# A change to a kernel

A Trainium2 kernel in Tile. Each change is traced through the code before it is run; then its result is given, and at the end why.

## The inputs

From the reference program:

~~~python
D_MODEL = 1024
BATCH = 1
SEQ = 256
DEPTH = 2
DEC_BATCH = 8
DEC_SEQ = 1
PAST_LEN = 256
PAGE_SIZE = 128
HEAD_DIM = D_MODEL // 16
HEADS_PER_GROUP = 4
ATTN_GROUPS = ((128, 1), (512, 4), (2048, 16))
N_GROUPS = len(ATTN_GROUPS)
N_HEADS = N_GROUPS * HEADS_PER_GROUP
ATTN_WIDTH = N_HEADS * HEAD_DIM
POOL_WINDOWS = (2, 4, 8, 16)
POOL_WIDTH = D_MODEL // 4
POOL_GROUP_DIM = POOL_WIDTH // len(POOL_WINDOWS)
POOL_STATE = max(POOL_WINDOWS) - 1
D_FF = ((8 * D_MODEL // 3 + 127) // 128) * 128
N_MOD = 9
IN_WIDTH = 3 * ATTN_WIDTH + POOL_WIDTH + 2 * D_MODEL
EPS = 1e-6
kernel_name = "hybrid_dilated_pool_decoder_step"
_drawn_inputs = setup_inputs
def setup_inputs(seed: int = 0) -> dict:
    key = jax.random.key(seed)
    ks = jax.random.split(key, 32)
    f32 = jnp.float32
    def nrm(k, shape, s):
        return jax.random.normal(k, shape, f32) * s
    def cshape(w):
        return (DEPTH, DEC_BATCH, min(w, PAST_LEN), HEADS_PER_GROUP, HEAD_DIM)
    w0, w1, w2 = ATTN_GROUPS[0][0], ATTN_GROUPS[1][0], ATTN_GROUPS[2][0]
    return {
        'x_prompt': nrm(ks[0], (BATCH, SEQ, D_MODEL), 1.0),
        'x_sample': nrm(ks[1], (DEC_BATCH, DEC_SEQ, D_MODEL), 1.0),
        'cache_k_g0': nrm(ks[2], cshape(w0), 1.0),
        'cache_v_g0': nrm(ks[3], cshape(w0), 1.0),
        'cache_k_g1': nrm(ks[4], cshape(w1), 1.0),
        'cache_v_g1': nrm(ks[5], cshape(w1), 1.0),
        'cache_k_g2': nrm(ks[6], cshape(w2), 1.0),
        'cache_v_g2': nrm(ks[7], cshape(w2), 1.0),
        'state_pool': nrm(ks[8], (DEPTH, DEC_BATCH, POOL_STATE, POOL_WIDTH), 1.0),
        'c_prompt': nrm(ks[9], (BATCH, D_MODEL), 1.0),
        'c_sample': nrm(ks[10], (DEC_BATCH, D_MODEL), 1.0),
        'w_ada': nrm(ks[11], (DEPTH, D_MODEL, N_MOD * D_MODEL), 0.5 * D_MODEL ** -0.5),
        'b_ada': nrm(ks[12], (DEPTH, N_MOD * D_MODEL), 0.02),
        'norm_g': 1.0 + nrm(ks[13], (DEPTH, 3, D_MODEL), 0.02),
        'ffn_w1': nrm(ks[14], (DEPTH, 2, D_MODEL, 2 * D_FF), D_MODEL ** -0.5),
        'ffn_w2': nrm(ks[15], (DEPTH, 2, D_FF, D_MODEL), D_FF ** -0.5),
        'w_in': nrm(ks[16], (DEPTH, D_MODEL, IN_WIDTH), D_MODEL ** -0.5),
        'q_norm_g': 1.0 + nrm(ks[17], (DEPTH, HEAD_DIM), 0.02),
        'k_norm_g': 1.0 + nrm(ks[18], (DEPTH, HEAD_DIM), 0.02),
        'w_oa': nrm(ks[19], (DEPTH, ATTN_WIDTH, D_MODEL), ATTN_WIDTH ** -0.5),
        'pool_w': nrm(ks[20], (DEPTH, len(POOL_WINDOWS), POOL_GROUP_DIM, POOL_GROUP_DIM), POOL_GROUP_DIM ** -0.5),
        'pool_scale': 1.0 + nrm(ks[21], (DEPTH, POOL_WIDTH), 0.02),
        'w_op': nrm(ks[22], (DEPTH, POOL_WIDTH, D_MODEL), POOL_WIDTH ** -0.5),
        'w_out': nrm(ks[23], (DEPTH, D_MODEL, D_MODEL), D_MODEL ** -0.5),
    }
def setup_inputs(seed=0):
    import zlib
    import numpy as np
    out = dict(_drawn_inputs(seed))
    spreads = {}
    factors = {'norm_g': 2.829, 'q_norm_g': 48.531, 'k_norm_g': 8.665, 'pool_scale': 8.0}
    for name, (base, spread) in spreads.items():
        noise = np.random.default_rng([zlib.crc32(name.encode()), seed]).standard_normal(out[name].shape)
        drawn = base * np.exp(spread * noise) if base else spread * noise
        out[name] = __import__('jax').numpy.asarray(drawn.astype(out[name].dtype))
    for name, factor in factors.items():
        out[name] = (out[name] * factor).astype(out[name].dtype)
    return out
~~~

## The kernel

This version passes the check below. Parts that the changes do not touch are left out, as marked.

~~~python
import heapq
from contextlib import ExitStack
import concourse.bass as bass
import concourse.tile as tile
from concourse import mybir
from concourse._compat import with_exitstack
F32 = mybir.dt.float32
F32R = mybir.dt.float32r
I32 = mybir.dt.int32
AF = mybir.ActivationFunctionType
OP = mybir.AluOpType
AX = mybir.AxisListType
PSUM = bass.MemoryType.PSUM
P = 128
D = 1024
KC = 8
FF = 2816
FC = 22
NP = 256
NS = 8
NT = NP + NS
DEPTH = 2
EPS = 1e-6
SEGS = ((0, 32), (32, 16), (48, 4))
PIECES = (([(0, 0, 13)], 0, 13), ([(0, 0, 13)], 13, 13), ([(0, 0, 6), (1, 6, 7)], 26, 13),
          ([(1, 0, 9), (2, 9, 4)], 39, 13))
ADA_RUNS = ((18, 6), (0, 6), (8, 6), (8, 6), (0, 6))
ADA_AT = ((2, 4, 6, 7, 9, 10, 12, 13, 15, 16, 18, 19, 21, 22, 24, 25, 27, 28), (),
          (61, 63, 65, 67, 69, 71, 73, 75), (95, 98, 101, 104, 107, 110, 113, 116), ())
FIRST = ((0, 4), (4, 6), (6, 8))
FIRST_LOADS = (("a", 0), ("w", 0), ("a", 1), ("w", 1), ("w", 2), ("a", 2), ("w", 3))
WARM = ((512, 14), (264, 10), (256, 10), (128, 10), (384, 8), (512, 6))
FIRST_ORDER = (("warm", 8), ("use", 0, 1), ("use", 0, 0), ("warm", 12), ("norm", 0), ("use", 1, 1),
               ("split", 0), ("warm", 3), ("use", 1, 0), ("warm", 1), ("norm", 1), ("mm", 0, 0), ("split", 1),
               ("warm", 3), ("split", 2), ("mm", 1, 0), ("mm", 0, 1), ("use", 2, 1), ("mm", 0, 2),
               ("use", 2, 0), ("mm", 1, 1), ("mm", 1, 2), ("norm", 2), ("mm", 2, 0), ("mm", 2, 2),
               ("mm", 2, 1), ("split", 3))
SLOPES = [2.0 ** (-8.0 * h / 12) for h in range(1, 13)]
C_DIST = 0
C_BO = C_DIST + 3 * 256
C_CNT = C_BO + 36
C_I2 = C_CNT + 2 * 16
C_FM = C_I2 + 64
C_G = C_FM + 2
C_PM = C_G + 16
C_BLK = C_PM + 2
C_NEG = C_BLK + 128
C_SB = C_NEG + 128
C_IW = C_SB + 55
C_LM = C_IW + 2
C_N = C_LM + 1
F_ID = 0
F_C = F_ID + 128
F_N = F_C + KC * 32
R_B = 0
R_G = R_B + DEPTH * 72
R_QG = R_G + DEPTH * 24
R_KG = R_QG + DEPTH
R_PS = R_KG + DEPTH
R_N = R_PS + DEPTH * 2
class Clock:
    LATENCY = 0.35
    def __init__(self):
        self.t, self.n, self.tasks = 0.0, 0, []
        self.free_at = {}
    def free(self, what):
        while self.free_at.get(what, 0.0) > self.t:
            yield min(self.free_at[what] - self.t, 0.3)
    def hold(self, what, eng=None):
        self.free_at[what] = eng.t + self.LATENCY if eng else 1e9
    def spawn(self, gen, delay=0.0):
        self.n += 1
        heapq.heappush(self.tasks, (self.t + delay, self.n, gen))
    def run(self, until):
        while self.tasks and self.tasks[0][0] <= until:
            _, n, gen = heapq.heappop(self.tasks)
            d = next(gen, None)
            if d is not None:
                heapq.heappush(self.tasks, (self.t + d, n, gen))
    def tick(self, dt):
        self.t += dt
        self.run(self.t)
    def drain(self):
        while self.tasks:
            self.t = max(self.t, self.tasks[0][0])
            self.run(self.t)
class Engine:
    def __init__(self, eng, clock, fixed, each):
        self.eng, self.clock, self.fixed, self.each, self.t = eng, clock, fixed, each, 0.0
    def __getattr__(self, name):
        f = getattr(self.eng, name)
        def emit(*a, **k):
            n = 1
            for d in (a[1] if name == "tensor_reduce" else a[0]).shape[1:]:
                n *= d
            self.t = max(self.t, self.clock.t + 0.2) + self.fixed + self.each * n
            return f(*a, **k)
        return emit
    def done(self):
        return max(0.0, self.t - self.clock.t) + Clock.LATENCY
class Weights:
    RAW, HI, LO = 3, 4, 4
    def __init__(self, nc, act, vec, src, extra, raw_pool, hi_pool, lo_pool, on_tile):
        self.nc, self.A, self.V = nc, act, vec
        self.rp, self.hp, self.lp = raw_pool, hi_pool, lo_pool
        self.on_tile, self.bufs = on_tile, self.HI
        self.src, self.slot, self.tiles = [], [], src.shape[0]
        for t in range(src.shape[0]):
            self.src += extra.get(t, [])
            self.slot.append(len(self.src))
            self.src.append(src[t])
        self.n = len(self.src)
        self.raw, self.hi, self.lo = {}, {}, {}
        self.loaded = self.high = self.low = self.seen = 0
    def load_to(self, n):
        while self.loaded < min(n, self.n):
            t = self.rp.tile([P, 16 * 128], F32, name="wraw")
            self.nc.sync.dma_start(t, self.src[self.loaded])
            self.raw[self.loaded] = t
            self.loaded += 1
    def half(self, i):
        return self.raw[self.slot[i // 2]][:, (i % 2) * 1024:(i % 2) * 1024 + 1024]
    def high_to(self, n):
        while self.high < min(n, 2 * self.tiles):
            i = self.high
            self.load_to(self.slot[i // 2] + 1)
            self.hi[i] = self.hp.tile([P, 1024], F32R, name="whi", bufs=self.bufs)
            self.A.copy(self.hi[i], self.half(i))
            self.high += 1
    def low_to(self, n):
        while self.low < min(n, 4 * self.tiles):
            i, c = self.low // 2, self.low % 2 * 512
            self.high_to(i + 1)
            if c == 0:
                self.lo[i] = self.lp.tile([P, 1024], F32R, name="wlo", bufs=self.bufs)
            self.V.tensor_tensor(self.lo[i][:, c:c + 512], self.half(i)[:, c:c + 512],
                                         self.hi[i][:, c:c + 512].bitcast(F32), op=OP.subtract)
            self.low += 1
    def get(self, b, ahead=True):
        t, i = b // 16, b // 8
        if ahead:
            while self.seen <= t:
                self.on_tile(self.seen)
                self.seen += 1
            self.high_to(i + self.HI)
            self.low_to(b // 4 + 2 * self.LO - 2)
            self.load_to(self.slot[t] + self.RAW)
        c = (b % 8) * 128
        return self.hi[i][:, c:c + 128], self.lo[i][:, c:c + 128]
@with_exitstack
def decoder_step_kernel(ctx: ExitStack, tc: tile.TileContext, wts, ada0, ada, xin, first_in, consts_in, sel_in,
# ... lines 152 to 154 left out
    pool = lambda name, bufs, **kw: ctx.enter_context(tc.tile_pool(name=name, bufs=bufs, **kw))
    cst = pool("cst", 1)
    modp = pool("modp", 2)
    hp = pool("hp", 1)
    rawp = pool("rawp", Weights.RAW)
    hip = pool("hip", Weights.HI)
    lop = pool("lop", Weights.LO)
    adap = pool("adap", 2)
    sml = pool("sml", 2)
    ps_mm = pool("ps_mm", 3, space=PSUM)
    ps_ada = pool("ps_ada", 1, space=PSUM)
    ps_sc = pool("ps_sc", 2, space=PSUM)
    ps_tr = pool("ps_tr", 1, space=PSUM)
    ps_oo = pool("ps_oo", 1, space=PSUM)
    ctx.enter_context(tc.manual_schedule())
    clock = Clock()
    V = Engine(nc.vector, clock, 0.12, 1.04e-3)
    A = Engine(nc.scalar, clock, 0.15, 0.86e-3)
    G = Engine(nc.gpsimd, clock, 0.15, 2.2e-3)
    fc = cst.tile([P, F_N], F32, name="fc")
    nc.scalar.dma_start(fc, first_in)
    par = cst.tile([P, R_N], F32, name="par")
    nc.scalar.dma_start(par, params_in)
    x = cst.tile([P, KC, NT], F32, name="x")
    cc = cst.tile([P, C_N], F32, name="cc")
    hs = cst.tile([P, 12, P], F32R, name="hs")
    nc.gpsimd.dma_start(hs, sel_in)
    ident = fc[:, F_ID:F_ID + 128]
    ones_d = cst.tile([P, P], F32, name="ones_d")
    G.memset(ones_d, 1.0 / D)
    sc_t = fc[:, F_C:F_C + KC * 32].rearrange("p (k t) -> p k t", t=32)
    A.activation(sc_t, sc_t, AF.Silu)
    qg8 = cst.tile([P, DEPTH], F32, name="qg8")
    cst1 = ones_d[:, 0:1]
    acc = cst.tile([P, 288], F32, name="acc")
    G.memset(acc[:, NT:288], 1.0)
    mods = [modp.tile([P, 9, KC, 9], F32, name="mods") for _ in range(DEPTH)]
    ada_order = [(l, k, q) for l in range(DEPTH) for k in range(9) for q in range(4)][8:]
    in_stream, in_fill = [], []
# ... lines 194 to 198 left out
    def ada_src(l, k, q):
        return ada[(l * 9 + k) * 4 + q - 8]
    def ada_load(n, pool_, tag, bufs):
        for _ in range(n):
            if in_fill:
                a = in_fill.pop(0)
                t = pool_.tile([P, 2, 4, 256], F32, name="araw", tag=tag, bufs=bufs)
                nc.sync.dma_start(t, ada_src(*a).rearrange("p (k c n) -> p k c n", k=2, c=4))
                ada_raw.append((a, t))
    def ada_acc_tile(q, ps_pool, tag):
        if q == 0:
            ada_acc["pa"] = ps_pool.tile([P, 256], F32, name="pa", tag=tag)
        return ada_acc["pa"]
    def ada_use(n, ps_pool, tag):
        done = []
        for _ in range(min(n, len(ada_raw))):
            (l, k, q), t = ada_raw.pop(0)
            pa = ada_acc_tile(q, ps_pool, tag)
            for r in range(2):
                for c in range(4):
                    nc.tensor.matmul(pa[32 * c:32 * c + 32], sc_t[:, 2 * q + r], t[:, r, c],
                                     start=(q + r == 0), stop=(q == 3 and r == 1), tile_position=(0, 32 * c))
            clock.t += 0.93
            if q == 3:
                done.append((l, k, 0, KC, pa))
        return done
    def ada_extra(s_, a):
        ada_raw.insert(0, (a, W.raw.pop(s_).rearrange("p (k c n) -> p k c n", k=2, c=4)))
        done = ada_use(1, ps_ada, "pa")
        yield 1.5
        for d in done:
            ada_finish(*d)
    def ada_steps(l, k, m0, m1, pa):
        n = m1 - m0
        tt = sml.tile([P, KC, 32], F32, name="tt", bufs=1)
        V.transpose(tt[:, 0:n].rearrange("p m t -> p (m t)"), pa)
        yield
        dst = mods[l][:, k, m0:m1]
        b = par[:, R_B + l * 72 + k * 8 + m0:R_B + l * 72 + k * 8 + m1]
        V.tensor_tensor(dst, tt[:, 0:n, 0:9], b.unsqueeze(2).to_broadcast([P, n, 9]), op=OP.add)
        yield
        if k % 3 == 1:
            g = par[:, R_G + l * 24 + (k // 3) * 8 + m0:R_G + l * 24 + (k // 3) * 8 + m1]
            V.scalar_tensor_tensor(dst, dst, 1.0, g.unsqueeze(2).to_broadcast([P, n, 9]),
                                           op0=OP.add, op1=OP.mult)
        elif k % 3 == 2:
            V.tensor_scalar(dst, dst, 0.5, None, op0=OP.mult)
    def ada_finish(*args):
        for _ in ada_steps(*args):
            pass
    class Filler:
        def __init__(self, pool_):
            self.pool, self.n, self.step, self.done = pool_, 0, 0, []
            now["fill"] = self
        def load(self):
            if self.n < 2:
                ada_load(1, adap, "araw", 2)
            else:
                ada_load(1, self.pool, "ax", 4)
            self.n += 1
        def use(self):
            self.step += 1
            self.done += ada_use(2, ps_sc, "sc") if self.step < 3 else ada_use(2, ps_ada, "pa")
        def finish(self):
            while self.done:
                ada_finish(*self.done.pop(0))
    now = {}
    copies = []
    for kv in range(2):
        copies.append((og0[kv], cg0[kv]))
        for src, dst in ((cg1, og1), (cg2, og2)):
            for i in range(4):
                copies.append((dst[kv, :, 2 * i:2 * i + 2], src[kv, :, 2 * i:2 * i + 2]))
    copies.append((opool, cpool))
    FILL_AT = {8, 11, 14, 17, 20, 23, 36, 40, 52, 54, 55, 56, 79, 81, 83, 85, 87, 89}
    COPY_AT = ({77, 79, 81}, {25, 27, 29} | set(range(60, 92, 2)))
    def on_tile(t):
        l, u = divmod(t, wts.shape[0] // DEPTH)
        for n, a in enumerate(at_tile.get(t, [])):
            clock.spawn(ada_extra(W.slot[t + 1] - len(at_tile[t]) + n, a), 2.5)
        if u in FILL_AT and "fill" in now:
            now["fill"].load()
        if t == 1:
            nc.sync.dma_start(cc, consts_in)
        if u in COPY_AT[l] and copies:
            o, i = copies.pop(0)
            nc.sync.dma_start(o, i)
    at_tile = {}
    for run, ts in zip(in_stream, ADA_AT):
        for n, t in zip(run, ts):
            at_tile.setdefault(t, []).append(n)
    W = Weights(nc, A, V, wts, {t + 1: [ada_src(*n) for n in v] for t, v in at_tile.items()}, rawp, hip, lop, on_tile)
    def rsqrt(v, y, t, a, side=iter(())):
        V.tensor_scalar(t, v.bitcast(I32), 1, None, op0=OP.logical_shift_right)
        next(side, None)
        V.tensor_scalar(y.bitcast(I32), t, -1.0, 1595932665.0, op0=OP.mult, op1=OP.add)
        next(side, None)
        V.scalar_tensor_tensor(a, y, -0.703952253, y, op0=OP.mult, op1=OP.mult)
        next(side, None)
        V.tensor_tensor(a, a, v, op=OP.mult)
        next(side, None)
        V.scalar_tensor_tensor(y, a, 0.703952253 * 2.38924456, y, op0=OP.add, op1=OP.mult)
        next(side, None)
        V.tensor_tensor(a, y, y, op=OP.mult)
        next(side, None)
        V.tensor_tensor(a, a, v, op=OP.mult)
        next(side, None)
        V.scalar_tensor_tensor(a, a, -10.0 / 3.0, a, op0=OP.add, op1=OP.mult)
        next(side, None)
        V.scalar_tensor_tensor(y, a, 5.0, y, op0=OP.add, op1=OP.mult)
    def sumsq(m):
        if m == 0:
            A.activation(acc[:, 0:NT], x[:, 0], AF.Square)
            return
        sq = sml.tile([P, NT], F32, name="sq", bufs=4)
        A.activation(sq, x[:, m], AF.Square)
        yield 0.0 if m == KC - 1 else A.done()
        V.scalar_tensor_tensor(acc[:, 0:NT], acc[:, 0:NT], EPS * D / P if m == KC - 1 else 0.0, sq,
                                       op0=OP.add, op1=OP.add)
    def rms(side=iter(())):
        ps = ps_oo.tile([P, 288], F32, name="oo")
        nc.tensor.matmul(ps, ones_d, acc, start=True, stop=True)
        vt = sml.tile([P, 9, 32], F32, name="vt", bufs=1)
        next(side, None)
        V.transpose(vt.rearrange("p b r -> p (b r)"), ps)
        return vt
    def rms_rows(vt, side=iter(())):
        y = sml.tile([P, 9], F32, name="ny")
        rsqrt(vt[:, :, 0], y, sml.tile([P, 9], I32, name="nt"), sml.tile([P, 9], F32, name="na"), side)
        rb = sml.tile([P, 9, 32], F32, name="rb", bufs=1)
        rb = rb.rearrange("p b r -> p (b r)")
        V.transpose(rb, y.unsqueeze(2).to_broadcast([P, 9, 32]))
        return rb
    def h_samples(l, i, m0, m1):
        md = mods[l]
        n = m1 - m0
        hs = sml.tile([P, KC, NS], F32, name="hs")[:, 0:n]
        sh = md[:, 3 * i, m0:m1, 1:9]
        V.tensor_tensor(hs, x[:, m0:m1, NP:NT], md[:, 3 * i + 1, m0:m1, 1:9], op=OP.mult)
        rb, hi, lo = yield
        h, lw = hi[:, m0:m1, NP:NT], lo[:, m0:m1, NP:NT]
        V.tensor_tensor(hs, hs, rb[:, NP:NT].unsqueeze(1).to_broadcast([P, n, NS]), op=OP.mult)
        yield
        V.tensor_tensor(h, hs, sh, op=OP.add)
        yield
        V.tensor_tensor(hs, hs, sh, op=OP.add)
        V.tensor_tensor(lw, hs, h.bitcast(F32), op=OP.subtract)
    def h_scale(l, i, m, rb, t):
        V.scalar_tensor_tensor(t, x[:, m, 0:NP], mods[l][:, 3 * i + 1, m, 0:1], rb[:, 0:NP],
                                       op0=OP.mult, op1=OP.mult)
    def h_shift(l, i, m, hi, t):
        A.activation(hi[:, m, 0:NP], t, AF.Identity, bias=mods[l][:, 3 * i, m, 0:1])
    def h_low(l, i, m, hi, lo, t):
        V.scalar_tensor_tensor(lo[:, m, 0:NP], t, mods[l][:, 3 * i, m, 0:1],
                                       hi[:, m, 0:NP].bitcast(F32), op0=OP.add, op1=OP.subtract)
    def new_h():
        return hp.tile([P, KC, NT], F32R, name="h_hi"), hp.tile([P, KC, NT], F32R, name="h_lo")
    def norm_mod(l, i, pool_, fill):
        fill.use()
        smp = h_samples(l, i, 0, KC)
        def before():
            if fill.done and fill.done[0][1] == 3 * i + 1:
                yield from ada_steps(*fill.done.pop(0))
            yield
            next(smp)
        side = before()
        vt = rms(side)
        fill.use()
        fill.use()
        rb = rms_rows(vt, side)
        hi, lo = new_h()
        smp.send((rb, hi, lo))
        ts = []
        for m in range(KC):
            ts.append(pool_.tile([P, NP], F32, name="ht", tag="ft", bufs=8))
            h_scale(l, i, m, rb, ts[m])
            h_shift(l, i, m, hi, ts[m])
            if m == 0:
                next(smp)
        next(smp, None)
        for m in range(KC):
            h_low(l, i, m, hi, lo, ts[m])
        fill.finish()
        return hi, lo
    def block(ps, b, ah, first, ahead=True):
        wh, wl = W.get(b, ahead)
        nc.tensor.matmul(ps, wh, ah, start=first, stop=False)
        nc.tensor.matmul(ps, wl, ah, start=False, stop=False)
        return wh
    def mm(ps, b, ops):
        n = len(ops)
        for k, (ah, al) in enumerate(ops):
            wh = block(ps, b + k, ah, k == 0)
            nc.tensor.matmul(ps, wh, al, start=False, stop=(k == n - 1))
            clock.tick(0.342)
        return b + n
    def mm_late(chunks, ops):
        n = len(ops)
        held = []
        for k, (ah, al) in enumerate(ops):
            for ps, b in chunks:
                held.append((k, ps, block(ps, b + k, ah, k == 0), al))
        for k, ps, wh, al in held:
            nc.tensor.matmul(ps, wh, al, start=False, stop=(k == n - 1))
        clock.tick(0.34 * n * len(chunks))
        return chunks[-1][1] + n
    def act_table(f):
        t = sml.tile([P, 1], F32, name="tab")
        A.activation(t, cst1, f)
    def acc_tile():
        return ps_mm.tile([P, NT], F32, name="mm")
    def residual(l, k, m, ps):
        g = mods[l][:, k, m]
        t = sml.tile([P, NS], F32, name="rs")
        V.scalar_tensor_tensor(x[:, m, 0:NP], ps[:, 0:NP], g[:, 0:1], x[:, m, 0:NP],
                                       op0=OP.mult, op1=OP.add)
        V.tensor_tensor(t, ps[:, NP:NT], g[:, 1:9], op=OP.mult)
        V.tensor_tensor(x[:, m, NP:NT], x[:, m, NP:NT], t, op=OP.add)
        if not (l == DEPTH - 1 and k == 8):
            clock.spawn(sumsq(m), 0.0 if m == KC - 1 else 0.8)
            clock.run(clock.t)
    def ffn(l, i, b, h, nxt):
        hh, hl = h
        with tc.tile_pool(name="ffn", bufs=1) as fp:
            ah = fp.tile([P, FC, NT], F32R, name="ah")
            al = fp.tile([P, FC, NT], F32R, name="al")
            fill = Filler(fp)
            if not nxt:
                del now["fill"]
            ops = [(hh[:, k], hl[:, k]) for k in range(KC)]
            ready = []
            if l + i == 0:
                ready, b = b, 2 * KC * len(b)
            def gated(c, pg, pu, s, a):
                A.activation(s, pg, AF.Silu)
                V.tensor_tensor(a, s, pu, op=OP.mult)
                yield V.done()
                A.copy(ah[:, c], a)
                yield A.done()
                V.tensor_tensor(al[:, c], a, ah[:, c].bitcast(F32), op=OP.subtract)
            for c in range(FC):
                if c < len(ready):
                    pg, pu = ready[c]
                else:
                    pg, pu = acc_tile(), acc_tile()
                if c < len(ready):
                    pass
                elif c == 0:
                    b = mm_late([(pg, b), (pu, b + KC)], ops)
                else:
                    b = mm(pg, b, ops)
                    b = mm(pu, b, ops)
                s = fp.tile([P, NT], F32, name="fsi", tag="ft", bufs=8)
                a = fp.tile([P, NT], F32, name="fa", tag="ft", bufs=8)
                clock.spawn(gated(c, pg, pu, s, a))
                clock.run(clock.t)
            ops = [(ah[:, k], al[:, k]) for k in range(FC)]
            for m in range(KC):
                py = acc_tile()
                b = mm(py, b, ops)
                residual(l, 3 * i + 2, m, py)
                if not nxt:
                    nc.sync.dma_start(yout[:, m], x[:, m])
            if nxt:
                h = norm_mod(*nxt, fp, fill)
        return b, h
    def mixer(l, b, h):
        hh, hl = h
        mp = ctx.enter_context(ExitStack())
        mp_ = mp.enter_context(tc.tile_pool(name="mix", bufs=1))
        ax = ExitStack()
        at = ax.enter_context(tc.tile_pool(name="att", bufs=1))
        hops = [(hh[:, k], hl[:, k]) for k in range(KC)]
        fill = Filler(None)
        tg = mp_.tile([P, 16, NT], F32, name="tg")
        oh = mp_.tile([P, 6, NT], F32R, name="oh")
        ol = mp_.tile([P, 6, NT], F32R, name="ol")
        ph = mp_.tile([P, 2, NT], F32R, name="ph")
        pl = mp_.tile([P, 2, NT], F32R, name="pl")
        rows = at.tile([P, 14, NT], F32, name="rows")
        qn = tg[:, 10:16]
        n16 = 16 + NP
        sqkv = at.tile([P, 9, 64], F32, name="sqkv")
        yq = at.tile([P, NT], F32, name="yq", tag="z")
        def kv_load(src, i):
            _, s0, n = PIECES[i]
            t = at.tile([P, n * 64], F32, name="kv", bufs=2)
            nc.sync.dma_start(t, src[l, :, s0 * 64:(s0 + n) * 64])
            return t
        def qk_chunk(j, ps, ss):
            dst = qn[:, j] if j < 6 else rows[:, j - 6]
            g = qg8[:, l:l + 1] if j < 6 else par[:, R_KG + l:R_KG + l + 1]
            sq = sml.tile([P, NT], F32, name="sq", bufs=4)
            A.activation(sq, ps, AF.Square)
            A.activation(dst, ps, AF.Copy, scale=g)
            st["sq"].append(sq)
            if j % 4 < 3:
                return
            yield A.done()
            i = j // 4
            for c in range(4):
                nc.tensor.matmul(ss[32 * c:32 * c + 32], cc[:, C_BO + 4 - 2 * i:C_BO + 36 - 2 * i], st["sq"].pop(0),
                                 start=(i == 0), stop=(i == 2), tile_position=(0, 32 * c))
            clock.t += 0.5
            if j == 11:
                clock.spawn(qk_norm(ss))
        def qk_norm(ss):
            v = at.tile([P, NT], F32, name="vq", tag="s", bufs=4)
            V.tensor_scalar(v, ss, EPS, None, op0=OP.add)
            t = at.tile([P, NT], I32, name="tq", tag="s", bufs=4)
            rsqrt(v, yq, t, t.bitcast(F32))
            yh, ys = [at.tile([P, NT], F32R, name="yr", tag="s", bufs=4) for _ in range(2)]
# ... lines 511 to 513 left out
            for j0 in range(0, 12, 2):
                yield from clock.free("sc")
                pb = [ps_sc.tile([P, NT], F32, name="sc") for _ in range(2)]
# ... lines 517 to 526 left out
        def v_rows():
            vt = st["vt"] = at.tile([P, 2, 768], F32, name="vt")
            for c in range(0, 6, 2):
                yield from clock.free("tr")
                pt = ps_tr.tile([P, 2, 2, 128], F32, name="tr")
                for t in range(2):
                    for e in range(2):
                        nc.tensor.transpose(pt[:, t, e], rows[:, 6 + c + e, t * 128:t * 128 + 128], ident)
                clock.t += 0.65
                A.copy(vt[:, :, c * 128:c * 128 + 256].rearrange("p t (e d) -> p t e d", e=2), pt)
                clock.hold("tr", A)
        def sample():
            for src, c0, t in ((qn, 0, 0), (rows, 0, 3), (rows, 6, 6)):
                z = at.tile([P, 3, 4, 2, NS, 2], F32, name="z", tag="z")
# ... lines 541 to 548 left out
                pz = ps_tr.tile([P, 3, 64], F32, name="tr")
# ... lines 550 to 555 left out
            s55 = at.tile([P, 55], F32, name="s55")
# ... lines 557 to 565 left out
            sp = at.tile([P, 3, 64], F32, name="sp")
# ... lines 567 to 569 left out
            m1 = at.tile([P, 1], F32, name="m1")
# ... lines 571 to 573 left out
            pt = ps_tr.tile([P, P], F32, name="tr")
            nc.tensor.transpose(pt, m1.to_broadcast([P, P]), ident)
            mb = at.tile([P, P], F32, name="mb")
            V.tensor_tensor(mb, pt, cc[:, C_NEG:C_NEG + 128], op=OP.add)
            nm = at.tile([P, 1], F32, name="nm")
# ... lines 579 to 581 left out
            p55 = at.tile([P, 55], F32, name="p55")
            l1 = at.tile([P, 1], F32, name="l1")
# ... lines 584 to 586 left out
            pt = ps_tr.tile([P, 1], F32, name="tr")
            nc.tensor.matmul(pt, cc[:, C_BLK:C_BLK + 128], l1, start=True, stop=True)
            rl = at.tile([P, 1], F32, name="rl")
# ... lines 590 to 592 left out
            os = at.tile([P, 3, 64], F32, name="os", tag="sp")
            o2 = at.tile([P, 64], F32, name="o2")
# ... lines 595 to 609 left out
            zo = at.tile([P, 3, 2, 64], F32, name="zo", tag="z")
# ... lines 611 to 614 left out
            po = ps_tr.tile([P, 6, NS], F32, name="tr")
# ... lines 616 to 624 left out
        def prompt(t, hp_):
# ... lines 626 to 630 left out
            s = [at.tile([P, 3, nk * 128], F32, name="s", bufs=4) for _ in range(2)]
            for gs in ((0, 1, 2),) if t == 0 else ((0, 1), (2,)):
                yield from clock.free("sc")
                sc = [ps_sc.tile([P, len(gs), nk * 128], F32, name="sc") for _ in range(2)]
# ... lines 635 to 648 left out
            nm = at.tile([P, 2], F32, name="pnm", bufs=2)
            l1 = at.tile([P, 2], F32, name="pl1", bufs=2)
            rl = at.tile([P, 2], F32, name="prl", bufs=2)
# ... lines 652 to 658 left out
            for e in range(2):
                sf = s[e].rearrange("p g k -> p (g k)")
                for q in range(nk):
                    yield from clock.free("tr")
                    pt = ps_tr.tile([P, 3, 128], F32, name="tr")
# ... lines 664 to 671 left out
            po = ps_oo.tile([P, 4, 128], F32, name="oo")
# ... lines 673 to 676 left out
                        nc.tensor.matmul(po[64 * e:64 * e + 64, g], st["vt"][:, kt, h_ * 64:h_ * 64 + 64],
                                         s[e][:, g, kt * 128:kt * 128 + 128], start=(kt == 0), stop=(kt == nk - 1),
                                         tile_position=(0, 64 * e))
# ... lines 680 to 684 left out
            of = at.tile([P, 4, 128], F32, name="of", bufs=2)
# ... lines 686 to 695 left out
        def pooling():
            sm = at.tile([P, 2, NS], F32, name="sm")
            sa = at.tile([P, 2, 16 + NT], F32, name="sa")
            sb = at.tile([P, 2, 16 + NP], F32, name="sb")
# ... lines 700 to 729 left out
            pp = [ps_sc.tile([P, NT], F32, name="sc") for _ in range(2)]
            for c in range(2):
                nc.tensor.matmul(pp[c], st["pw"][:, c], sa[:, c, 16:], start=True, stop=True)
# ... lines 733 to 743 left out
        def start():
            if st.get("qk") and st.get("v"):
                clock.spawn(v_rows())
                clock.spawn(sample())
                for i in range(4):
                    clock.spawn(prompt(i // 2, i % 2))
        st = {"scored": 0, "ended": 0, "sq": []}
        kv = []
        def kv_next():
            n = st["kvn"]
            st["kvn"] += 1
            if n < 2 * len(PIECES):
                kv.append((kv_load(ksamp if n < len(PIECES) else vsamp, n % len(PIECES)), clock.t + 6.0))
            yield
        def kv_wait():
            while not kv or kv[0][1] > clock.t:
                yield 0.3
        st["kvn"] = 0
        st["state"] = at.tile([P, 2, NS, 15], F32, name="state")
        nc.gpsimd.dma_start(st["state"], state[l])
        st["pw"] = at.tile([P, 2, P], F32, name="pw")
        nc.gpsimd.dma_start(st["pw"], poolw_in[l])
        ss = ps_oo.tile([P, NT], F32, name="oo")
        two = [acc_tile(), acc_tile()]
        b = mm_late([(two[0], b), (two[1], b + KC)], hops)
        for j in range(36):
# ... lines 770 to 785 left out
            elif j < 20:
# ... lines 787 to 790 left out
                if j == 19:
                    clock.spawn(pooling(), 0.5)
            else:
                while j == 30 and st["scored"] < 4:
                    clock.tick(0.2)
                A.activation(tg[:, j - 20], ps, AF.Tanh, scale=0.5)
        while not st.get("pool"):
            clock.tick(0.2)
        for m in range(KC):
            pp = acc_tile()
            b = mm(pp, b, [(ph[:, k], pl[:, k]) for k in range(2)])
            V.scalar_tensor_tensor(tg[:, 8 + m], tg[:, 8 + m], 1.0, pp, op0=OP.add, op1=OP.mult)
        clock.drain()
        ax.close()
        with tc.tile_pool(name="out", bufs=1) as op_:
            fill.pool = op_
            mh, ml = new_h()
            def merged(m):
                V.tensor_tensor(tg[:, m], tg[:, m], tg[:, 8 + m], op=OP.add)
                yield V.done()
                A.copy(mh[:, m], tg[:, m])
                yield A.done()
                V.tensor_tensor(ml[:, m], tg[:, m], mh[:, m].bitcast(F32), op=OP.subtract)
            for m in range(KC):
                pa = acc_tile()
                b = mm(pa, b, [(oh[:, k], ol[:, k]) for k in range(6)])
                V.scalar_tensor_tensor(tg[:, m], tg[:, m], 1.0, pa, op0=OP.add, op1=OP.mult)
                clock.spawn(merged(m))
                clock.run(clock.t)
# ... lines 820 to 824 left out
            for m in range(KC):
                if m > 1:
                    py.append(acc_tile())
                    b = mm(py[m], b, mops)
                residual(l, 5, m, py[m])
            h = norm_mod(l, 2, op_, fill)
        mp.close()
        return b, h
    hi, lo = new_h()
    ne = 1 + max(a[1] for op, *a in FIRST_ORDER if op == "mm")
    early = [(acc_tile(), acc_tile())]
    if ne > 1:
        early.append((acc_tile(), ps_tr.tile([P, NT], F32, name="tr")))
    if ne > 2:
        early.append(tuple(ps_sc.tile([P, NT], F32, name="sc") for _ in range(2)))
    with tc.tile_pool(name="start", bufs=1) as sp:
        first = {}
        def first_load(j):
            m0, m1 = FIRST[j]
            for k in (1, 0):
                n = KC * 128 * (m1 - m0)
                t = sp.tile([P, n], F32, name="a0", tag=f"a{n}",
                            bufs=2 * sum(m1 - m0 == b - a for a, b in FIRST))
                o = KC * 256 * m0 + (1 - k) * n
                nc.sync.dma_start(t, ada0[:, o:o + n])
                first[j, k] = t.rearrange("p (k c n) -> p k c n", k=KC, c=4)
        def first_use(j, k):
            m0, m1 = FIRST[j]
            pa = ps_ada.tile([P, 32 * (m1 - m0)], F32, name="pa")
            t = first.pop((j, k))
            for r in range(KC):
                for c in range(4):
                    nc.tensor.matmul(pa[32 * c:32 * c + 32], sc_t[:, r], t[:, r, c],
                                     start=(r == 0), stop=(r == KC - 1), tile_position=(0, 32 * c))
            ada_finish(0, k, m0, m1, pa)
        def first_norm(j):
            m0, m1 = FIRST[j]
            smp = h_samples(0, 0, m0, m1)
            next(smp)
            smp.send((rb, hi, lo))
            next(smp)
            ts = [sp.tile([P, NP], F32, name="ht", bufs=4) for m in range(m0, m1)]
            for m, t in zip(range(m0, m1), ts):
                h_scale(0, 0, m, rb, t)
                h_shift(0, 0, m, hi, t)
            next(smp, None)
            for m, t in zip(range(m0, m1), ts):
                h_low(0, 0, m, hi, lo, t)
        def first_products(j, *tiles):
            for t in tiles:
                for e in range(2):
                    for k in range(*FIRST[j]):
                        ps = early[t][e]
                        wh = block(ps, 16 * t + KC * e + k, hi[:, k], k == 0, False)
                        nc.tensor.matmul(ps, wh, lo[:, k], start=False, stop=(k == KC - 1))
        def first_split(t):
            if t != 2 or ne < 3:
                W.high_to(2 * t + 2)
                W.low_to(4 * t + 4)
                return
            pools = W.hp, W.lp
            W.hp, W.lp, W.bufs = sp, sp, 2
            for n in (5, 6):
                W.high_to(n)
                W.low_to(2 * n)
            W.hp, W.lp, W.bufs = *pools, W.HI
        def warm(n):
            if n:
                pw = ps_oo.tile([P, P], F32, name="oo")
                for _ in range(n):
                    nc.tensor.matmul(pw, ones_d, ones_d, start=True, stop=True)
        nc.sync.dma_start(x, xin)
        for op, j in FIRST_LOADS:
            if op == "a":
                first_load(j)
            else:
                W.load_to(j + 1)
        for m in range(KC):
            for _ in sumsq(m):
                pass
        wr = sp.tile([P, 512], F32R, name="wr")
        G.memset(wr.bitcast(F32), 1.0)
        for n, c in WARM:
            pw = ps_oo.tile([P, n], F32, name="oo")
            for _ in range(c):
                nc.tensor.matmul(pw, wr[:, 0:P], wr[:, 0:n], start=True, stop=True)
        vt = rms()
        rb = rms_rows(vt)
        V.tensor_scalar(par[:, R_G:R_PS], par[:, R_G:R_PS], 0.375, None, op0=OP.mult)
        V.tensor_scalar(qg8, par[:, R_QG:R_QG + DEPTH], 0.125, None, op0=OP.mult)
        for op, *a in FIRST_ORDER:
            {"warm": warm, "use": first_use, "norm": first_norm, "split": first_split, "mm": first_products}[op](*a)
    b, h = early, (hi, lo)
    for l in range(DEPTH):
        b, h = ffn(l, 0, b, h, (l, 1))
        b, h = mixer(l, b, h)
        b, h = ffn(l, 2, b, h, (l + 1, 0) if l + 1 < DEPTH else None)
        if l + 1 == DEPTH:
            for o, i in copies:
                nc.sync.dma_start(o, i)
def _constants():
    import numpy as np
    c = np.zeros((P, C_N), np.float32)
    sel = np.zeros((P, 12, P), np.float32)
# ... lines 929 to 940 left out
    for k in range(2):
        for half in range(2):
            w = 2 ** (2 * k + half + 1)
            cnt = np.minimum(w, np.arange(16) + 1)
            o = C_CNT + k * 16
            c[64 * half:64 * half + 64, o:o + 16] = (np.float32(w) / cnt.astype(np.float32))[None]
            c[64 * half:64 * half + 64, C_IW + k] = 1.0 / w
    c[p, C_I2 + p % 64] = 1
    c[p, C_FM + p // 64] = 1
# ... lines 950 to 952 left out
    same = (p[:, None] % 32) == (p[None, :] % 32)
# ... lines 954 to 957 left out
    for g, (s0, n) in enumerate(SEGS):
# ... lines 959 to 961 left out
        c[:, C_SB + 52 + g] = np.where(seg == 0, 0, -big)
    return c, sel
def _first(call):
    import numpy as np
    f = np.zeros((P, F_N), np.float32)
    f[:, F_ID:F_ID + 128] = np.eye(P)
    ct = np.zeros((P, KC, 32), np.float32)
    ct[:, :, :9] = call.T.reshape(KC, P, 9).transpose(1, 0, 2)
    f[:, F_C:] = ct.reshape(P, -1)
    return f
def _sample_rows(caches, l):
    import numpy as np
    out = []
    for g, (s0, n) in enumerate(SEGS):
        a = caches[g][l][:, ::(1, 4, 16)[g]]
        a = a.reshape(NS, 4, n, 2, 2, 64).transpose(1, 3, 0, 4, 2, 5)
        out.append(a.reshape(P, n, 64))
    return np.concatenate(out, axis=1)
def kernel(**inputs):
    import numpy as np
# ... lines 982 to 986 left out
    def blocks(w, order):
        k, m = w.shape
        t = w.reshape(k // P, P, m // P, P)
        return t.transpose(*order)
    def tiles(w):
        w = w.reshape(-1, 16, P, P)
        return w.transpose(0, 2, 1, 3).reshape(-1, P, 2048)
# ... lines 994 to 1016 left out
    par[:, R_QG:R_KG] = np.tile(a["q_norm_g"], (1, 2)).T
    par[:, R_KG:R_PS] = np.tile(a["k_norm_g"], (1, 2)).T
# ... lines 1019 to 1047 left out
    for name, v in ins.items():
        v = np.ascontiguousarray(v)
        arrays[f"in_{name}_dram"] = v
        args.append(nc.dram_tensor(f"in_{name}_dram", v.shape, f32, kind="ExternalInput").ap())
    for name, shape in outs.items():
        args.append(nc.dram_tensor(f"out_{name}_dram", shape, f32, kind="ExternalOutput").ap())
# ... lines 1054 to 1075 left out
~~~

## The check

Each version is built for the chip and then run in the instruction-level simulator with its race detector on. The run must end, and the outputs must be finite and agree with the reference within bounds. A version can fail by a data race, a semaphore race, a deadlock, NaN or inf, wrong values, a read of memory that it has not written, or a refusal by the build. The simulator fills memory that was never written with NaN and refuses most reads of bytes that still belong to an earlier tile. Tile gives a tile its slot at its first write; tiles of one tag take their slots in the order in which the code first writes them, while other ready work may be reordered; a deadlock over slots is found when the kernel is built. The race detector takes semaphore waits and drains, with what follows from them, as order. Queue order serves between TensorE's matmuls and transposes, except in the row-tile case below; on another engine it does not order a compute instruction's write after an earlier compute instruction's read, whatever the distance. It also counts as data races, when nothing orders them, two engines on one PSUM bank and 32-partition quadrant, reads included; two matmuls from different row tiles of one tiling mode into one bank and quadrant; and two Pool instructions in which different Q7 cores both read or both write the same 16 partitions, the cores being counted from each operand's start partition. A wait on an engine's compute instruction covers its earlier compute instructions. Most reads of SBUF or PSUM bytes last written under another tensor's name are refused, padding included.

## Change 1, to the kernel above

~~~diff
--- before.py
+++ after.py
@@ -25,16 +25,19 @@
 PIECES = (([(0, 0, 13)], 0, 13), ([(0, 0, 13)], 13, 13), ([(0, 0, 6), (1, 6, 7)], 26, 13),
           ([(1, 0, 9), (2, 9, 4)], 39, 13))
 ADA_RUNS = ((18, 6), (0, 6), (8, 6), (8, 6), (0, 6))
-ADA_AT = ((2, 4, 6, 7, 9, 10, 12, 13, 15, 16, 18, 19, 21, 22, 24, 25, 27, 28), (),
+ADA_AT = ((4, 6, 7, 9, 10, 12, 13, 15, 16, 18, 19, 21, 22, 24, 25, 27, 28, 29), (),
           (61, 63, 65, 67, 69, 71, 73, 75), (95, 98, 101, 104, 107, 110, 113, 116), ())
-FIRST = ((0, 4), (4, 6), (6, 8))
-FIRST_LOADS = (("a", 0), ("w", 0), ("a", 1), ("w", 1), ("w", 2), ("a", 2), ("w", 3))
-WARM = ((512, 14), (264, 10), (256, 10), (128, 10), (384, 8), (512, 6))
-FIRST_ORDER = (("warm", 8), ("use", 0, 1), ("use", 0, 0), ("warm", 12), ("norm", 0), ("use", 1, 1),
-               ("split", 0), ("warm", 3), ("use", 1, 0), ("warm", 1), ("norm", 1), ("mm", 0, 0), ("split", 1),
-               ("warm", 3), ("split", 2), ("mm", 1, 0), ("mm", 0, 1), ("use", 2, 1), ("mm", 0, 2),
-               ("use", 2, 0), ("mm", 1, 1), ("mm", 1, 2), ("norm", 2), ("mm", 2, 0), ("mm", 2, 2),
-               ("mm", 2, 1), ("split", 3))
+FIRST = ((0, 2), (2, 4), (4, 6), (6, 7), (7, 8))
+FIRST_LOADS = (("a", 0), ("w", 0), ("a", 1), ("w", 1), ("a", 2), ("w", 2), ("a", 3), ("a", 4), ("w", 3))
+FIRST_ORDER = (("warm", 26), ("use", 0, 1), ("rms",), ("high", 0), ("norm", 0), ("low", 0), ("high", 1), ("low", 2),
+               ("warm", 4), ("use", 1, 1), ("mm", 0, 0), ("scale", 1), ("low", 1), ("low", 3), ("use", 1, 0),
+               ("norm", 1), ("warm", 4), ("mm", 1, 0), ("scale", 2), ("high", 2), ("low", 4), ("high", 3), ("low", 6),
+               ("mm", 0, 1), ("low", 5), ("low", 7), ("use", 2, 1), ("scale", 3), ("mm", 1, 1), ("use", 2, 0),
+               ("norm", 2), ("warm", 2), ("mm", 2, 0), ("mm", 2, 1), ("high", 4), ("low", 8), ("use", 3, 1),
+               ("high", 5), ("low", 10), ("scale", 4), ("mm", 0, 2), ("use", 3, 0), ("norm", 3), ("low", 9), ("low", 11),
+               ("mm", 1, 2), ("mm", 2, 2), ("use", 4, 1), ("mm", 3, 0), ("mm", 3, 1), ("use", 4, 0), ("norm", 4),
+               ("mm", 3, 2), ("mm", 4, 0), ("mm", 4, 1), ("mm", 4, 2), ("high", 6), ("low", 12), ("low", 13),
+               ("high", 7), ("low", 14), ("low", 15))
 SLOPES = [2.0 ** (-8.0 * h / 12) for h in range(1, 13)]
 C_DIST = 0
 C_BO = C_DIST + 3 * 256
@@ -127,6 +130,12 @@
             self.hi[i] = self.hp.tile([P, 1024], F32R, name="whi", bufs=self.bufs)
             self.A.copy(self.hi[i], self.half(i))
             self.high += 1
+    def low_one(self, n):
+        j, c = n // 2, n % 2 * 512
+        if j not in self.lo:
+            self.lo[j] = self.lp.tile([P, 1024], F32R, name="wlo", bufs=self.bufs)
+        self.V.tensor_tensor(self.lo[j][:, c:c + 512], self.half(j)[:, c:c + 512],
+                                     self.hi[j][:, c:c + 512].bitcast(F32), op=OP.subtract)
     def low_to(self, n):
         while self.low < min(n, 4 * self.tiles):
             i, c = self.low // 2, self.low % 2 * 512
@@ -178,7 +187,6 @@
     x = cst.tile([P, KC, NT], F32, name="x")
     cc = cst.tile([P, C_N], F32, name="cc")
     hs = cst.tile([P, 12, P], F32R, name="hs")
-    nc.gpsimd.dma_start(hs, sel_in)
     ident = fc[:, F_ID:F_ID + 128]
     ones_d = cst.tile([P, P], F32, name="ones_d")
     G.memset(ones_d, 1.0 / D)
@@ -278,8 +286,9 @@
             clock.spawn(ada_extra(W.slot[t + 1] - len(at_tile[t]) + n, a), 2.5)
         if u in FILL_AT and "fill" in now:
             now["fill"].load()
-        if t == 1:
+        if t == 5:
             nc.sync.dma_start(cc, consts_in)
+            nc.gpsimd.dma_start(hs, sel_in)
         if u in COPY_AT[l] and copies:
             o, i = copies.pop(0)
             nc.sync.dma_start(o, i)
@@ -856,20 +865,23 @@
                 for c in range(4):
                     nc.tensor.matmul(pa[32 * c:32 * c + 32], sc_t[:, r], t[:, r, c],
                                      start=(r == 0), stop=(r == KC - 1), tile_position=(0, 32 * c))
-            ada_finish(0, k, m0, m1, pa)
+            return ada_steps(0, k, m0, m1, pa)
+        def first_scale(j):
+            m0, m1 = FIRST[j]
+            V.tensor_tensor(xr[:, m0:m1], x[:, m0:m1], rb[:, 0:NT].unsqueeze(1).to_broadcast([P, m1 - m0, NT]),
+                            op=OP.mult)
         def first_norm(j):
             m0, m1 = FIRST[j]
-            smp = h_samples(0, 0, m0, m1)
-            next(smp)
-            smp.send((rb, hi, lo))
-            next(smp)
-            ts = [sp.tile([P, NP], F32, name="ht", bufs=4) for m in range(m0, m1)]
-            for m, t in zip(range(m0, m1), ts):
-                h_scale(0, 0, m, rb, t)
-                h_shift(0, 0, m, hi, t)
-            next(smp, None)
-            for m, t in zip(range(m0, m1), ts):
-                h_low(0, 0, m, hi, lo, t)
+            n = m1 - m0
+            for m in range(m0, m1):
+                sc, sh = mods[0][:, 1, m, 0:1], mods[0][:, 0, m, 0:1]
+                A.activation(hi[:, m, 0:NP], xr[:, m, 0:NP], AF.Identity, scale=sc, bias=sh)
+                A.activation(xr[:, m, 0:NP], xr[:, m, 0:NP], AF.Identity, scale=sc, bias=sh)
+            hs = xr[:, m0:m1, NP:NT]
+            V.tensor_tensor(hs, hs, mods[0][:, 1, m0:m1, 1:9], op=OP.mult)
+            V.tensor_tensor(hs, hs, mods[0][:, 0, m0:m1, 1:9], op=OP.add)
+            V.tensor_copy(hi[:, m0:m1, NP:NT], hs)
+            V.tensor_tensor(lo[:, m0:m1], xr[:, m0:m1], hi[:, m0:m1].bitcast(F32), op=OP.subtract)
         def first_products(j, *tiles):
             for t in tiles:
                 for e in range(2):
@@ -877,22 +889,30 @@
                         ps = early[t][e]
                         wh = block(ps, 16 * t + KC * e + k, hi[:, k], k == 0, False)
                         nc.tensor.matmul(ps, wh, lo[:, k], start=False, stop=(k == KC - 1))
-        def first_split(t):
-            if t != 2 or ne < 3:
-                W.high_to(2 * t + 2)
-                W.low_to(4 * t + 4)
-                return
+        def first_high(i):
             pools = W.hp, W.lp
-            W.hp, W.lp, W.bufs = sp, sp, 2
-            for n in (5, 6):
-                W.high_to(n)
-                W.low_to(2 * n)
+            if i // 2 == 2:
+                W.hp, W.lp, W.bufs = sp, sp, 2
+            W.high_to(i + 1)
+            W.hp, W.lp, W.bufs = *pools, W.HI
+        def first_low(n):
+            pools = W.hp, W.lp
+            if n // 4 == 2:
+                W.hp, W.lp, W.bufs = sp, sp, 2
+            W.low_one(n)
+            W.low = n + 1
             W.hp, W.lp, W.bufs = *pools, W.HI
         def warm(n):
-            if n:
-                pw = ps_oo.tile([P, P], F32, name="oo")
-                for _ in range(n):
-                    nc.tensor.matmul(pw, ones_d, ones_d, start=True, stop=True)
+            pw = ps_oo.tile([P, 512], F32, name="oo")
+            for _ in range(n):
+                nc.tensor.matmul(pw, wr[:, 0:P], wr, start=True, stop=True)
+        def first_rms():
+            vt = rms()
+            steps = first_use(0, 0)
+            rows_ = rms_rows(vt, steps)
+            for _ in steps:
+                pass
+            return rows_
         nc.sync.dma_start(x, xin)
         for op, j in FIRST_LOADS:
             if op == "a":
@@ -904,16 +924,19 @@
                 pass
         wr = sp.tile([P, 512], F32R, name="wr")
         G.memset(wr.bitcast(F32), 1.0)
-        for n, c in WARM:
-            pw = ps_oo.tile([P, n], F32, name="oo")
-            for _ in range(c):
-                nc.tensor.matmul(pw, wr[:, 0:P], wr[:, 0:n], start=True, stop=True)
-        vt = rms()
-        rb = rms_rows(vt)
+        xr = sp.tile([P, KC, NT], F32, name="xr")
         V.tensor_scalar(par[:, R_G:R_PS], par[:, R_G:R_PS], 0.375, None, op0=OP.mult)
         V.tensor_scalar(qg8, par[:, R_QG:R_QG + DEPTH], 0.125, None, op0=OP.mult)
         for op, *a in FIRST_ORDER:
-            {"warm": warm, "use": first_use, "norm": first_norm, "split": first_split, "mm": first_products}[op](*a)
+            if op == "use":
+                for _ in first_use(*a):
+                    pass
+            elif op == "rms":
+                rb = first_rms()
+                first_scale(0)
+            else:
+                {"warm": warm, "norm": first_norm, "scale": first_scale, "high": first_high, "low": first_low,
+                 "mm": first_products}[op](*a)
     b, h = early, (hi, lo)
     for l in range(DEPTH):
         b, h = ffn(l, 0, b, h, (l, 1))
~~~

### Trace

1. The diff, hunk by hunk.
- Constants: `ADA_AT[0]` drops 2 and gains 29. `FIRST` becomes five ranges. `FIRST_LOADS` and `FIRST_ORDER` are rewritten and `WARM` goes.
- `low_one` is new: one 512-column half of a `wlo` tile.
- The `hs` selector DMA moves into `on_tile`, and `cc` moves from `t == 1` to `t == 5`.
- `first_use` returns the `ada_steps` generator. `first_scale` is new. `first_norm` works on a new tile `xr` [128, 8, 264].
- `first_split` becomes `first_high`/`first_low`. `warm` uses `wr` into a 512-column `oo` tile. `first_rms` is new.
- The dispatch loop handles "use" and "rms" itself.

2. Does each product find its weight halves written? `get(b, False)` returns `lo[b//8]` at column `(b%8)*128`. ("mm",0,0) has k = 0, 1 with b = 0, 1, 8, 9, which need low 0 and low 2; both stand before it, as do high 0 and high 1. ("mm",1,0), k = 2, 3, ends at column 511: same halves. ("mm",2,0), k = 4, 5, needs low 1 and 3, issued earlier. Tile 1: ("mm",0,1) needs low 4 and 6, issued just before; ("mm",2,1) needs 5 and 7, issued. Tile 2: ("mm",0,2) follows low 8 and 10; ("mm",2,2) follows 9 and 11. Every half is written under its own tile name before it is read.

3. Does every accumulation chain run from `k == 0` to `k == KC - 1`? For tiles 0, 1 and 2 the list holds j = 0, 1, 2, 3, 4 in that order, the last with k = 7 and `stop`. `ne` is 1 + 2 = 3, so six accumulators exist, each a PSUM tile in its own bank. Open groups of these six accumulators therefore never share a bank, and one group's `start` clears only its own.

4. Is each normalized chunk ready? ("norm",0) follows ("use",0,1) and "rms", which runs use 0,0 and `first_scale(0)`. Norm 1 follows use 1,1, scale 1, use 1,0. Norm 2 follows scale 2, use 2,1, use 2,0. Norm 3 follows scale 3, use 3,1, use 3,0. Norm 4 follows use 4,1, scale 4, use 4,0. Each mm j stands after norm j. The `par[:, R_G:R_PS]` scaling still precedes the first use of k = 1.

5. Is the arithmetic the same? Before, it was `x*scale*rb + shift`; now `xr = x*rb`, then an ACTIVATE with `scale=sc, bias=sh`. The Trainium skill's ScalarE page gives func(scale*in + bias), with both allowed as [128,1] pointers. `hi` gets it as F32R, then `xr` gets it in place as fp32, so `lo = xr - hi` is the rounding rest. Samples: `xr[..., NP:NT]` times `mods[0][:, 1, m0:m1, 1:9]` plus the k = 0 row, shapes [128, n, 8] throughout; `tensor_copy` writes `hi`'s 256:264 before `lo` reads the whole span. `rb` is 288 wide and `rb[:, 0:NT]` lies inside it. The values agree.

6. Does the second ACTIVATE in place race with the first, which reads the same `xr`? Queue order alone would not serve. Both accesses name the tile `xr`, so Tile records the write-after-read and supplies the semaphore wait; nothing here bypasses it by a critical section or another name. VectorE's `lo` read is tracked likewise.

7. Does `first_rms` break the interleave? `rms()` emits the matmul into `oo` and its transpose. `first_use(0, 0)` then emits matmuls into `pa`, whose earlier tile has already had its transpose traced. `rms_rows` steps `ada_steps` by `next(side, None)`: transpose into `tt`, then the bias add, then the end for k = 0. Only one `ada_steps` is open, so `tt` with one buffer suffices. `rb` is assigned in the enclosing scope before `first_scale(0)`.

8. Warm: `pw` is [128, 512] fp32, exactly one 2 KiB bank. `wr` is set by `G.memset` before the loop over `FIRST_ORDER`. The next `oo` tile waits for the previous one's release. `xr` is also created before that loop.

9. Slots of `wraw`, three buffers. With `ADA_AT` starting at 4, `slot[0..3]` is 0..3, so ("w",3) now loads weight tile 3, into the slot of raw 0. It waits for high 0, high 1 and low 0..3. On the sync queue it is last, behind all a-loads, and those reads depend only on loads ahead of it. No cycle forms. Tags: width 2 gives 6 tiles of `a2048` in 6 buffers, width 1 gives 4 of `a1024` in 4.

10. Slots of `whi`/`wlo`. `hip` takes 0, 1, 2, 3, then 6, 7; 4 and 5 go to `sp` with two buffers, since `i // 2 == 2` and `n // 4 == 2`. Tile 6 reuses 0, last read by ("mm",4,0), which stands before ("high",6). Afterwards `W.high` is 8 and `W.low` is 16. The FFN starts at b = 48: `high_to(10)` makes 8 and 9 in the slots of 2 and 3, read last by ("mm",4,1). `low_to(18)` starts at low 16, c = 0, a fresh tile. The counters join.

11. Streamed ada. New `ADA_AT[0]` has 18 entries, matching 18 streamed items. First: t = 4, extra at source 5, `slot[5] - 1 = 5`; `load_to(slot[3] + 3)` = 6 has it loaded at t = 3. Middle: item 3 ends k = 2 at t = 9, well before `residual(0, 2, ...)` past tile 23. Last: t = 29, popped 2.5 later, finished before `norm_mod` after tile 32. At 27 and 28 the copy for tile t+2 waits on the extra's matmuls; PE work ahead of those needs only weights already copied. No deadlock.

12. `cc` and `hs` are loaded at t = 5, reached at b = 80 in the first FFN. Their printed readers (`C_BO`, `C_BLK`, `C_NEG`) are in the mixer, so the DMAs are traced first. The DMA into F32R stays on gpsimd, where a cast is allowed.

13. Space. `sp` grows by `xr`, 8 * 264 * 4 = 8448 bytes, less `ht`, 4096: net 4352 bytes. The a-tags stay at 65536. New `sp`: 65536 + 16384 + 2048 + 8448 = 92416. The printed outer pools come to about 127700, which with the mixer's printed tiles (about 90000) already exceeds 208 KiB; so the limit in force or the carveout is set out of view. The total cannot be closed against a limit; the start phase stands a little above the printed mixer.

14. The host packing of `ada0` and any use of `FIRST` there are in left-out lines of `kernel`. The device offset `KC * 256 * m0 + (1 - k) * n` stays consistent with a packing driven by `FIRST`.

15. Weighing. No order, slot, chain or value fault was found on the printed lines. The riskiest new access is the in-place ACTIVATE on `xr` after the read for `hi`, closed by Tile's tracking on the one tile `xr = sp.tile([P, KC, NT], F32, name="xr")`. What remains is the 4352 bytes and the unseen packing. The forecast is a pass.

Verdict before the run: it passes the check (chance of passing: 80 in 100).

### Result

The version deadlocked.

~~~text
DeadlockException: Deadlock detected!
Tile fa_1213 (needed by I-1215, InstTensorTensor from kernel.py::100) is waiting for a slot of tag 'ft' of pool 'ffn' (bufs=8); all of that tag's slots are held by fa_1060, fa_1136, fa_833, fa_837, fa_841, fa_915, fa_990, fsi_1212.
Tile mm_1292 (needed by I-1297, InstMatmult from kernel.py::394) is waiting for a slot of tag 'mm' (without tag= or offset=, a tile's tag is its name) of pool 'ps_mm' (bufs=3); all of that tag's slots are held by mm_1140, mm_1216, mm_1217.
Tile wraw_1333 (needed by I-1334, InstDMACopy from kernel.py::121) is waiting for a slot of tag 'wraw' (without tag= or offset=, a tile's tag is its name) of pool 'rawp' (bufs=3); all of that tag's slots are held by wraw_1178, wraw_1223, wraw_1254.
If the tiles on a line above must be live at the same time, raise bufs= for their tag or give some of them another tag.
  line 1077, in kernel: with _tile.TileContext(nc) as tc:
~~~

## Trying a fix

The `ft` line is the root: seven `fa` tiles and `fsi_1212` fill its 8 buffers. VectorE waits for `fa_1213` (chunk 7), while the `h_low`-like subtracts of `gated` that would free them stand later in its fixed order. The `mm` and `wraw` lines follow. `V.t` and `A.t` grow through the start phase, but its products never move `clock.t`. Recounted, they reach about 27.1 and 17.8. Chunk 0's `V.done()` wakes at 27.8; `A.done()` then puts its subtract near 32.5, whereas chunk 7 emits at about 30.1. The sixteen ACTIVATEs of the new `first_norm` add 3.0 to `A.t`, and dropping 2 from `ADA_AT` takes 0.93 from the clock before chunk 7. The clock must count the start phase. More buffers would leave the false backlog.

~~~diff
--- before.py
+++ after.py
@@ -938,4 +938,5 @@
                 {"warm": warm, "norm": first_norm, "scale": first_scale, "high": first_high, "low": first_low,
                  "mm": first_products}[op](*a)
+    clock.t = max(clock.t, V.t, A.t)
     b, h = early, (hi, lo)
     for l in range(DEPTH):
~~~

With the clock raised to about 27.1 and no task pending there, each `gated` resumes shortly after its first product, so its subtract precedes the next few `fa` tiles and 8 buffers suffice. Later delays are relative, and the backlog would have decayed before the mixer. The patch takes no space. The remaining risks are a fault that the build had not reached, such as the tighter run 27, 28, 29 over three `wraw` buffers, and unseen packing. They weigh little. Chance of passing: 84 in 100.

The patched version passed the check.

The pass bears out that the late emission caused the stall, and shows the tighter `wraw` run builds; the times themselves are a hand model. The patch cures the fault, adds no instruction and keeps the change, but drops the start backlog from the model; it was not run on a chip. "sixteen ACTIVATEs ... add 3.0" is false: sixteen cost about 5.9, eight more than before, hence 3.0. The try's "The clock must count the start phase" names the mend that was made; ticking the clock inside `first_products` would be another place for it, and was not run.

## Why change 1 failed

The check states the rule: tiles of one tag are first written in code order; and `tc.manual_schedule()` fixes each engine's order, so a tile cannot take a slot whose last reader stands later in the same engine's order. Before the change a margin in the modelled times protected `gated`: by the same count chunk 0's subtract came near 29.5, ahead of chunk 7's spawn near 31.1.

On a chip. The build stops while the instructions are being ordered, so no program exists and nothing reaches a chip.

The trace in hindsight. No step visited `gated`, `Engine.done` or tag `ft`. Step 10 followed the handover into the first FFN for the weights only and ended "The counters join". The simulated clock is also carried over, and it was not joined to the engine times.

Step 11 used the clock ("popped 2.5 later") and concluded "No deadlock" without asking when other spawned tasks resume. It also noted the moved `ADA_AT` entries without seeing that one `clock.t += 0.93` is lost before chunk 7. Step 15's "No order, slot, chain or value fault" therefore claimed too much.

Step 5 checked the values of the two ACTIVATEs per chunk, yet each also adds about 0.37 to `A.t`. Summing `fixed + each * n` over the start phase and comparing it with eight `ft` slots and 5.47 per chunk would have shown the hazard. The failing version misses by about two microseconds in the model, so the sum had to be done with care.

To carry over. Where emission order comes from a modelled clock, a change to the engine calls before a loop can also change when delayed tasks are emitted. Recompute those resume times against the number of slots the tasks still hold, even when the loop itself is unchanged.
